# A change to a kernel

A Trainium2 kernel in raw Bass. Each change is traced through the code before it is run; then its result is given, and at the end why.

## The inputs

From the reference program:

~~~python
D_MODEL = 1024
BATCH = 1
SEQ = 256
DEPTH = 1
HEAD_DIM = 64
MOBA_HEADS = 4
MOBA_BLOCK = 256
MOBA_TOPK = 3
MOBA_Q_CHUNK = 32
FOX_HEADS = 4
ATTN_Q_BLOCK = 128
CONV_CH = 256
CONV_K = 31
MLA_HEADS = 4
MLA_Q_LORA = 256
MLA_KV_LORA = 128
MLA_NOPE = 64
MLA_ROPE = 32
MLA_V = 64
ROPE_THETA = 10000.0
BRANCH_W = 256
N_BRANCH = 4
N_GROUPS = 4
EXPERTS_PER_GROUP = 8
N_EXPERTS = N_GROUPS * EXPERTS_PER_GROUP
TOPK_IN_GROUP = 2
EXPERT_FF = 256
MOE_ROW_BLOCK = 128
NORM_EPS = 1e-6
NEG_INF = -1e30
MOBA_W = MOBA_HEADS * HEAD_DIM
FOX_W = FOX_HEADS * HEAD_DIM
IN_COLS = 3 * MOBA_W + 3 * FOX_W + FOX_HEADS + 2 * CONV_CH + MLA_Q_LORA + MLA_KV_LORA + MLA_ROPE
kernel_name = "hybrid_moba_fox_conv_mla_hmoe"
_drawn_inputs = setup_inputs
def setup_inputs(seed: int = 0) -> dict:
    key = jax.random.key(seed)
    ks = jax.random.split(key, 26)
    f32 = jnp.float32
    nrm = lambda k, shape, sc: jax.random.normal(k, shape, f32) * sc
    L = DEPTH
    return {
        "x": nrm(ks[0], (BATCH, SEQ, D_MODEL), 1.0),
        "norm1_g": 1.0 + nrm(ks[1], (L, D_MODEL), 0.02),
        "w_in": nrm(ks[2], (L, D_MODEL, IN_COLS), D_MODEL ** -0.5),
        "b_forget": 4.0 + nrm(ks[3], (L, FOX_HEADS), 0.5),
        "conv_w": nrm(ks[4], (L, CONV_K, CONV_CH), CONV_K ** -0.5),
        "conv_b": nrm(ks[5], (L, CONV_CH), 0.02),
        "conv_ln_g": 1.0 + nrm(ks[6], (L, CONV_CH), 0.02),
        "conv_ln_b": nrm(ks[7], (L, CONV_CH), 0.02),
        "mla_gq": 1.0 + nrm(ks[8], (L, MLA_Q_LORA), 0.02),
        "mla_wuq": nrm(ks[9], (L, MLA_Q_LORA, MLA_HEADS * (MLA_NOPE + MLA_ROPE)), MLA_Q_LORA ** -0.5),
        "mla_gkv": 1.0 + nrm(ks[10], (L, MLA_KV_LORA), 0.02),
        "mla_wukv": nrm(ks[11], (L, MLA_KV_LORA, MLA_HEADS * (MLA_NOPE + MLA_V)), MLA_KV_LORA ** -0.5),
        "w_gate": nrm(ks[12], (L, N_BRANCH, D_MODEL, D_MODEL), D_MODEL ** -0.5),
        "b_gate": nrm(ks[13], (L, N_BRANCH, D_MODEL), 0.02),
        "w_branch": nrm(ks[14], (L, N_BRANCH, BRANCH_W, D_MODEL), BRANCH_W ** -0.5),
        "w_out": nrm(ks[15], (L, D_MODEL, D_MODEL), D_MODEL ** -0.5),
        "norm2_g": 1.0 + nrm(ks[16], (L, D_MODEL), 0.02),
        "w_router_group": nrm(ks[17], (L, D_MODEL, N_GROUPS), D_MODEL ** -0.5),
        "b_router_group": nrm(ks[18], (L, N_GROUPS), 0.01),
        "w_router_expert": nrm(ks[19], (L, D_MODEL, N_EXPERTS), D_MODEL ** -0.5),
        "b_router_expert": nrm(ks[20], (L, N_EXPERTS), 0.01),
        "w_exp_gate": nrm(ks[21], (L, N_EXPERTS, D_MODEL, EXPERT_FF), D_MODEL ** -0.5),
        "w_exp_up": nrm(ks[22], (L, N_EXPERTS, D_MODEL, EXPERT_FF), D_MODEL ** -0.5),
        "w_exp_down": nrm(ks[23], (L, N_EXPERTS, EXPERT_FF, D_MODEL), EXPERT_FF ** -0.5),
        "final_g": 1.0 + nrm(ks[24], (D_MODEL,), 0.02),
    }
def setup_inputs(seed=0):
    import zlib
    import numpy as np
    out = dict(_drawn_inputs(seed))
    spreads = {}
    factors = {'conv_ln_b': 15.98,
     'mla_gq': 3.167,
     'mla_gkv': 4.641,
     'b_gate': 3.142,
     'b_router_group': 14.304,
     'b_router_expert': 27.202,
     'final_g': 23.252,
     'b_forget': 24.696,
     'conv_b': 5.073,
     'conv_ln_g': 8.0,
     'norm2_g': 4.47}
    for name, (base, spread) in spreads.items():
        noise = np.random.default_rng([zlib.crc32(name.encode()), seed]).standard_normal(out[name].shape)
        drawn = base * np.exp(spread * noise) if base else spread * noise
        out[name] = __import__('jax').numpy.asarray(drawn.astype(out[name].dtype))
    for name, factor in factors.items():
        out[name] = (out[name] * factor).astype(out[name].dtype)
    return out
~~~

## The kernel

This version passes the check below. Parts that the changes do not touch are left out, as marked.

~~~python
from contextlib import ExitStack
import numpy as np
import concourse.bass as bass
from concourse import mybir
F32 = mybir.dt.float32
F32R = mybir.dt.float32r
I32 = mybir.dt.int32
ALU = mybir.AluOpType
ACT = mybir.ActivationFunctionType
AXX = mybir.AxisListType.X
P = 128
D = 1024
T = 256
TT = T // P
KD = D // P
HD = 64
HEADS = 4
NE = 32
EG = 8
NG = 4
# ... lines 21 to 24 left out
QUAD = 4
STEP_SLOTS = 256
STATIC = 8
WIDE = 16
CAP_WIDE, CAP_NARROW = 64, 32
STEP_FROM = (0, 4, 16, 8, 12, 24)
# ... lines 31 to 33 left out
RING = 20
OVER_CAP = 128
TILE_LAG = 2
MAX_UNITS = 16
# ... lines 38 to 43 stand in the diff
NRAW = 3
PARTW = 4 * 260
NPART = 4
W_IN_UNITS = [("cq", 2052, 2308), ("ckv", 2308, 2468), ("fox_v", 1280, 1540), ("fox_q", 768, 1024),
# ... lines 48 to 99 left out
def trunk_kernel(nc, A, out):
    ctx = ExitStack()
    with ctx:
# ... lines 103 to 109 left out
        names = """params_in ident_in tables_in norm_in wmla_in bias_in router_in
# ... lines 111 to 113 left out
            cq_step
            ckv_step krope_sb kpe_ps kpe_ready
            wrot_ready zeros_ready consts_ready mla_ps mla_evac rope_mul
# ... lines 117 to 123 stand in the diff
            redone out_ready stored router_chain sel_part sel_chain step_chain x_chain acc_ready order_chain wsel_part
            slot_weight wsel_ready over_moved warm""".split()
        s = type("Semaphores", (), {n: ctx.enter_context(nc.semaphore(n)) for n in names})
# ... lines 127 to 144 left out
        XH = sb("act_hi", [P, KD * T], F32R)
        XL = sb("act_lo", [P, KD * T], F32R)
        WHL = sb("w_parts", [P, 2, NPART * PARTW], F32R)
        WH, WL = WHL[:, 0, :], WHL[:, 1, :]
        H = sb("residual", [P, TT, D])
        M = sb("merged_t", [P, KD * T])
        SEL = sb("select", [P, TT, STEP_SLOTS], F32R)
# ... lines 152 to 156 left out
        def carver(area_ap, size):
            used = [0]
            def carve(n, start=None):
                if start is not None:
                    used[0] = start
                a = area_ap[:, used[0]:used[0] + n]
                used[0] += n
                assert used[0] <= size, used[0]
                return a
            carve.used = lambda: used[0]
            return carve
# ... lines 168 to 184 left out
        def tab(name, rows=slice(0, P)):
            a, b = TAB[name]
            return TABS[rows, a:b] if b <= NKEEP else MTABS[rows, a - NKEEP:b - NKEEP]
        ident = tab("ident")
        tri = tab("tri")
        ones_mat = tri[:, P:2 * P]
# ... lines 191 to 216 left out
        RANK = mo(TT * NE).rearrange("p (t e) -> p t e", t=TT)
# ... lines 218 to 240 left out
                      both(words[:, EXTRA_AT:EXTRA_AT + 2 * SLOT])]
        LATE, EXTRA = 2 * 8, 2 * 9
        def ring_slot(r):
# ... lines 244 to 255 stand in the diff
        PAR = vv(NROWS)
        HPAR = vv(4)
        G1 = vv(KD)
        FG_COLS = G1
        G2 = vv(KD)
        BF = vv(HEADS)
        BR = vv(36)
        SS = vv(2)
        RS = vv(2)
# ... lines 265 to 274 left out
        HGB = vv(32)
        kept = carver(PAR[:, 2:NROWS], NROWS - 2)
        POS, KEPT_OG, KEPT_OE1, KEPT_OE2 = kept(NE), kept(TT * NG), kept(TT * EG), kept(TT * EG)
        CNT = HGB
        UNITS_OF = BR[:, 0:1 + MAX_UNITS]
        gap = (EXTRA_AT - MISC_AT) // 2
        LIST = alias("expert_list", "w_parts", MISC_AT, gap, I32)
# ... lines 282 to 291 left out
        bank = [ctx.enter_context(nc.psum_tensor(f"bank{i}", [P, 512], F32)) for i in range(8)]
        PA, PB, BRB, S0, S1, PT, PV, MISC = bank
        OUT = (S0, S1, PT, PV)
        HT = (PA, PB, BRB, MISC)
# ... lines 296 to 308 left out
        def unit_dma(n):
            raw = RAW[n % NRAW]
            if n < NIN:
                _, a, b = W_IN_UNITS[n]
# ... lines 313 to 327 left out
        def part(w, q, cols=slice(0, 1024)):
            at = (q % NPART) * PARTW
# ... lines 330 to 351 left out
        def tiles(n, pair):
            at = STEP_FROM[n]
# ... lines 354 to 356 left out
        LOADS = []
# ... lines 358 to 367 left out
        def given_back(i):
            _, kind, g = LOADS[i - RING]
# ... lines 370 to 377 left out
        def y_part(low, half):
            return YP[:, low, half * 512:half * 512 + 512]
        def y_bank(pair, half, gathering):
            return STEP_Y if half == 0 or (pair == 1 and gathering) else SPARE
        def turned_bank(n, pair):
            return TURNED if pair else HIDDEN if isinstance(n, int) and n == 0 else SPARE
        PAIRS = [(3, 0), (3, 1), (1, 0), (1, 1), (0, 0), (0, 1)]
        block = ctx.enter_context(nc.Block())
        def f32(ap):
            return ap.bitcast(F32)
        def stripes(ap):
            return ap.rearrange("p (q k) -> p k q", k=KD)
        def by_k(ap):
            return ap.rearrange("p (k q) -> p k q", k=KD)
        @block.sync
        def _(sp):
            for t in range(TT):
                sp.dma_start(H[:, t, :], x_v[:, t, :]).then_inc(x_tile_in[t], 16)
            def load_unit(n):
                if n >= NRAW:
                    sp.wait_ge(s.w_lo, 2 * (n - NRAW) + 2)
                dst, src = unit_dma(n)
                if n:
                    sp.dma_start(dst, src).then_inc(raw_in[n % NRAW], 16)
                else:
                    sp.dma_start(dst[:, :, 0:P], src[:, :, 0:P]).then_inc(s.first_half, 16)
                    sp.dma_start(dst[:, :, P:2 * P], src[:, :, P:2 * P]).then_inc(raw_in[n % NRAW], 16)
            def load_branch(g):
                if g >= NRAW:
                    sp.wait_ge(s.branch_ps, g - NRAW + 1)
                dst, src = branch_dma(g)
                sp.dma_start(dst, src).then_inc(branch_in[g % NRAW], 16)
# ... lines 410 to 413 left out
            for n in range(UNITS):
# ... lines 415 to 425 left out
                if n == NRAW:
                    sp.dma_start(BF, A["b_forget"][0].partition_broadcast(P)).then_inc(s.bias_in, 16)
                    sp.dma_start(BR[:, 0:4], A["b_router_group"][0].partition_broadcast(P)).then_inc(s.bias_in, 16)
                    sp.dma_start(BR[:, 4:36], A["b_router_expert"][0].partition_broadcast(P)).then_inc(s.bias_in, 16)
# ... lines 430 to 439 left out
                    sp.dma_start(G2, A["norm2_g"][0].rearrange("(p k) -> p k", k=KD)).then_inc(s.router_in, 16)
# ... lines 441 to 449 left out
            for t in range(TT):
                sp.dma_start(H[:, t, :], x_v[:, t, :]).then_inc(x_tile_in[t], 16)
            sp.wait_ge(s.merged, NGATE - 4)
            sp.wait_ge(s.x_split, KD)
            sp.dma_start(FG_COLS, A["final_g"].rearrange("(p k) -> p k", k=KD)).then_inc(s.router_in, 16)
            sp.dma_start(WR[:, :, 0:NG], A["w_router_group"][0].rearrange("(p k) n -> p k n", k=KD)).then_inc(s.router_in, 16)
            sp.dma_start(WR[:, :, NG:36], A["w_router_expert"][0].rearrange("(p k) n -> p k n", k=KD)).then_inc(s.router_in, 16)
            for i, n in ((8, UNITS - 3), (9, UNITS - 2), (10, UNITS - 1)):
                sp.wait_ge(s.w_lo, 2 * n + 2)
                load_expert(i, LOADS[i][0])
# ... lines 460 to 469 stand in the diff
                if kind == 0:
                    sp.wait_ge(s.gate_ps, g + 1)
                elif kind == 1:
# ... lines 473 to 481 left out
            for i in ISSUE[static:]:
                position, kind, _ = LOADS[i]
# ... lines 484 to 499 left out
            count = sp.value_load(LIST[0:1, NE:NE + 1], min_val=0, max_val=MAX_OVER)
            with sp.If(count > 0):
                with sp.Fori(0, count) as j:
                    sp.wait_ge(s.hid_ps, j * 2 + GROUPS)
                    sp.wait_ge(s.y_ps, j * 4 + 2 * GROUPS)
                    for u in range(2):
                        e = sp.value_load(LIST[0:1, bass.ds(j * 2 + (NE + 1 + u), 1)], min_val=0, max_val=NE - 1)
                        for kind, slot in ((0, 2 * u), (1, 2 * u + 1), (2, 4 + u)):
                            sp.dma_start(ring_slot(slot), (e_gate, e_up, e_down)[kind][e]).then_inc(exp_in[slot], 16)
# ... lines 509 to 515 left out
        def _(pool):
# ... lines 517 to 525 left out
            for g in range(NGATE):
                wb = BRAW[g % NRAW].rearrange("p (j n) -> p j n", j=2)
                pool.wait_ge(s.branch_w_hi, g + 1)
                nc.gpsimd.tensor_tensor(BWL[g % NRAW], wb, f32(BWH[g % 2]), ALU.subtract).then_inc(s.branch_w_lo, 1)
                if g % 4 == 0:
# ... lines 531 to 536 stand in the diff
            act.dma_start(G1, A["norm1_g"][0].rearrange("(p k) -> p k", k=KD)).then_inc(s.norm_in, 16)
            def root(dst, total, count):
                return nc.scalar.activation(dst, total, ACT.Sqrt, bias=EPSV, scale=1.0 / count)
            def warm_roots():
# ... lines 541 to 543 left out
            for t in range(TT):
                act.wait_ge(x_tile_in[t], 16)
                nc.scalar.activation(M[:, t * D:(t + 1) * D], H[:, t, :], ACT.Square, accum_out=SS[:, t:t + 1]).then_inc(s.sumsq, 1)
                act.wait_ge(s.sumsq, t + 1)
                root(RS[:, t:t + 1], SS[:, t:t + 1], D).then_inc(s.xroot, 1)
# ... lines 549 to 579 left out
            def attend(p):
                b, hp = PAIRS[p]
                for h in range(2):
# ... lines 583 to 585 left out
                    nc.scalar.activation((PTS, PTS2)[h], (PT, MISC)[h][:, 0:384], ACT.Copy).then_inc(s.pt_sb, 1)
                act.wait_ge(s.pv_ps, 2 * p + 2)
                nc.scalar.activation(YT[b][:, hp, :], PV[:, 0:T], ACT.Copy).then_inc(s.attn_ready, 1)
            def projection(n):
# ... lines 590 to 593 left out
                if kind.endswith("q"):
                    nc.scalar.activation(flat(Q[b]), pb[:, :], ACT.Copy).then_inc(s.proj_evac, 1)
# ... lines 596 to 626 left out
            for n in range(NIN + NGATE + 1):
# ... lines 628 to 644 left out
                if n == 2:
                    act.wait_ge(s.part_done, 4)
                    nc.scalar.activation(CKV, PB[:, 0:T], ACT.Copy)
                    nc.scalar.activation(TMPB[:, 0:T], PB[:, 0:T], ACT.Square).then_inc(s.ckv_step, 1)
# ... lines 649 to 659 left out
                if n == 6:
                    act.wait_ge(s.part_done, 12)
                    act.wait_ge(s.kpe_ps, 1)
                    nc.scalar.activation(TMPB, PB[:, :], ACT.Copy).then_inc(s.conv_a_sb, 1)
# ... lines 664 to 667 left out
                if n == 10:
                    act.wait_ge(s.part_done, 20)
                    nc.scalar.activation(VM[:, 0, :], PB[:, 0:T], ACT.Copy)
                    nc.scalar.activation(VM[:, 1, :], MISC[:, 0:T], ACT.Copy).then_inc(s.proj_evac, 1)
# ... lines 672 to 696 left out
            for t in range(TT):
                act.wait_ge(s.h_ready, 2 * t + 2)
                nc.scalar.activation(XL[:, t * D:(t + 1) * D], H[:, t, :], ACT.Square, accum_out=SS[:, t:t + 1])\
                    .then_inc(s.h_sq, 1)
                def residual_root():
                    act.wait_ge(s.h_sq, t + 1)
                    root(RS[:, t:t + 1], SS[:, t:t + 1], D).then_inc(s.h_root, 1)
                def residual_hi():
# ... lines 705 to 721 stand in the diff
            nc.scalar.activation(RB[:, 18:20], RB[:, 16:18], ACT.Exp).then_inc(s.router_exp, 1)
            def tanh_gate(n, pair):
                after(act, s.hid_ps, n * 2 + pair + 1)
# ... lines 725 to 732 left out
            def take_gathered(n, b, src):
                after(act, s.gather_ps, n * 4 + b + 1)
                for k in (2 * b, 2 * b + 1):
                    nc.scalar.activation(M[:, k * T:(k + 1) * T], src[:, (k % 2) * T:(k % 2 + 1) * T], ACT.Copy,
                                         scale=G2[:, k:k + 1]).then_inc(s.xe_ready, 1)
# ... lines 738 to 760 left out
            act.wait_ge(s.router_in, 64)
# ... lines 762 to 766 left out
            count = act.value_load(LIST[0:1, NE:NE + 1], min_val=0, max_val=MAX_OVER)
# ... lines 768 to 779 left out
            nc.scalar.activation(LAST_Y[:, 0, :], HIDDEN[:, :], ACT.Copy, scale=WS[:, 1:2]).then_inc(s.y_hi, 1)
# ... lines 781 to 785 left out
            nc.scalar.activation(LAST_Y2[:, 0:T], STEP_Y[:, 0:T], ACT.Copy, scale=WS[:, 1:2]).then_inc(s.y_hi, 1)
            act.wait_ge(s.half_added, 2)
            square(1, 0, SS).then_inc(s.final_sq, 1)
            with act.If(count > 0):
# ... lines 790 to 793 left out
                act.wait_ge(s.o_ps, count * 4 + 2 * GROUPS)
# ... lines 795 to 813 left out
        def _(dve):
# ... lines 815 to 910 left out
            for n in range(NIN + NGATE + 1):
# ... lines 912 to 936 left out
                if n == 2:
# ... lines 938 to 940 left out
                    V.tensor_tensor(TMPB[64:128, T:2 * T], PB[64:128, T:2 * T],
                                    tab("kcs", slice(64, 128)), ALU.mult).then_inc(s.krope_sb, 1)
                if n == 4:
                    dve.wait_ge(s.fox_ln, 1)
                    V.scalar_tensor_tensor(FLOG.rearrange("p t h -> p (t h)"), FW[:, 0:8], 0.0, FW[:, 24:32], ALU.min,
                                           ALU.subtract).then_inc(s.fox_ready, 1)
# ... lines 947 to 950 left out
                    V.tensor_tensor(TMPA[:, 0:T], PT[:, 0:T], tab("cos"), ALU.mult).then_inc(s.rope_mul, 1)
                    V.tensor_tensor(TMPA[:, T:2 * T], PT[:, T:2 * T], tab("sin"), ALU.mult).then_inc(s.rope_mul, 1)
# ... lines 953 to 961 left out
                    V.tensor_copy(VMLA.rearrange("p t c -> p (t c)"), BRB[:, :]).then_inc(s.mla_evac, 1)
                if n == 5:
                    dve.wait_ge(s.kpe_ps, 1)
                    for h in range(HEADS):
                        at = rope_row(h)
# ... lines 967 to 971 left out
                    for h in range(HEADS):
                        at = 64 * (h % 2)
# ... lines 974 to 1015 left out
            def residual(t):
                dve.wait_ge(x_tile_in[t], 32)
                for half in range(2):
                    dve.wait_ge(s.tile_done, 2 * t + half + 1)
                    c = slice(half * 512, half * 512 + 512)
                    V.tensor_tensor(H[:, t, c], H[:, t, c], OUT[2 * t + half][:, :], ALU.add).then_inc(s.h_ready, 1)
# ... lines 1022 to 1043 stand in the diff
                ins.then_inc(s.router_chain, 1)
                dve.wait_ge(s.router_chain, rc[0])
            rb = carver(RB, 320)
            GD = rb(8).rearrange("p (t g) -> p t g", t=TT)
            GE = rb(8).rearrange("p (t g) -> p t g", t=TT)
            DM = rb(2)
            EX2 = rb(2)
            one = lambda: rb(2)
# ... lines 1052 to 1060 stand in the diff
            OE1, OE2 = (v.rearrange("p (t e) -> p t e", t=TT) for v in (KEPT_OE1, KEPT_OE2))
            O32 = all_()
            def spread(v, n):
# ... lines 1064 to 1112 stand in the diff
                rlink(V.reduce_sum(PG, GE, AXX))
                rlink(V.reciprocal(PG, PG))
                rlink(V.tensor_scalar(W1, EX2, 1.0, None, ALU.add))
                rlink(V.reciprocal(W1, W1))
                rlink(V.tensor_tensor(WGT[:, 0, :], W1, PG, ALU.mult))
                rlink(V.tensor_tensor(WGT[:, 1, :], WGT[:, 0, :], EX2, ALU.mult))
# ... lines 1119 to 1130 left out
            index = tab("iota")[:, 0:NE]
            def across(v):
                return v.unsqueeze(1).to_broadcast([P, NE, NE])
            def down_to(v):
# ... lines 1135 to 1144 stand in the diff
                V.tensor_scalar(KEY[:, 0:STATIC], below(STATIC), -1000.0, -92000.0, ALU.mult, ALU.add).then_inc(s.key_ready, 1)
            def order_places():
                dve.wait_ge(s.columns_ps, 1)
# ... lines 1148 to 1181 left out
            def overflow_list(n):
# ... lines 1183 to 1185 left out
                work = words(4 * NE)
# ... lines 1187 to 1200 left out
                for c in range(0, MAX_UNITS, 4):
                    done = work.rearrange("p (u e) -> p u e", u=4)
                    unit = tab("iota")[:, c:c + 4].unsqueeze(2).to_broadcast([P, 4, NE])
                    olink(V.tensor_tensor(done, unit, POS.unsqueeze(1).to_broadcast([P, 4, NE]), ALU.is_ge))
                    olink(V.reduce_sum(UNITS_OF[:, 1 + c:5 + c], done, AXX))
                olink(V.tensor_scalar(UNITS_OF[:, 1:1 + MAX_UNITS], UNITS_OF[:, 1:1 + MAX_UNITS], NE - 1.0, None, ALU.min))
                olink(V.scalar_tensor_tensor(key[:, 0:MAX_OVER], tab("iota")[:, 0:MAX_OVER], 2.0,
# ... lines 1208 to 1220 stand in the diff
                for t in range(TT):
                    V.tensor_tensor(WSEL[:, t, :].rearrange("p (e c) -> p e c", e=QUAD),
                                    f32(SEL[:, t, :]).rearrange("p (e c) -> p e c", e=QUAD),
                                    WT[:, t, n * QUAD:(n + 1) * QUAD].unsqueeze(2).to_broadcast([P, QUAD, CAP_WIDE]), ALU.mult)\
                        .then_inc(s.wsel_ready, 1)
            def place(n, part, place):
                after(dve, s.wselt_ps, n * 2)
                after(dve, s.gather_ps, n * 4)
                slot = tab("iota")[:, 0:STEP_SLOTS]
                for t in range(TT):
                    V.tensor_scalar(SEL[:, t, :], slot, place(0, t), None, ALU.is_equal).then_inc(s.sel_part, 1)
# ... lines 1232 to 1235 left out
                    V.tensor_scalar(WSEL2, slot, place(1, t), WGT[:, 1, t:t + 1], ALU.is_equal, ALU.mult).then_inc(s.wsel_part, 1)
                    after(dve, s.sel_part, part * 2 + t + 1)
                    V.scalar_tensor_tensor(SEL[:, t, :], slot, place(1, t), f32(SEL[:, t, :]), ALU.is_equal, ALU.add)\
                        .then_inc(s.sel_chain, 1)
                    after(dve, s.wsel_part, part * 4 + 2 * t + 2)
                    V.tensor_tensor(WSEL[:, t, :], WSEL[:, t, :], WSEL2, ALU.add).then_inc(s.wsel_ready, 1)
            def y_low(n, pair, half, gathering=False):
                after(dve, s.y_hi, n * 4 + 2 * pair + half + 1)
                V.scalar_tensor_tensor(y_part(1, half), y_bank(pair, half, gathering)[:, :],
                                       WS[:, pair:pair + 1], f32(y_part(0, half)),
                                       ALU.mult, ALU.subtract).then_inc(s.y_split, 1)
# ... lines 1247 to 1257 left out
            def slot_weights(n, pair):
                after(dve, s.wselt_ps, n * 2 + pair + 1)
                V.reduce_max(WS[:, pair:pair + 1], TURNED[:, 0:T], AXX).then_inc(s.slot_weight, 1)
# ... lines 1261 to 1273 left out
                y_low(n, 1, 1, select_next is not None)
                if select_next is not None:
                    slot_weights(n + 1, 0)
# ... lines 1277 to 1290 stand in the diff
            slot_weights(0, 0)
            hidden(0, 1)
            slot_weights(0, 1)
# ... lines 1294 to 1307 left out
            count = dve.value_load(LIST[0:1, NE:NE + 1], min_val=0, max_val=MAX_OVER)
# ... lines 1309 to 1311 left out
            V.tensor_tensor(DIAGONAL.rearrange("p (q k) -> p q k", k=KD), ident.unsqueeze(2).to_broadcast([P, P, KD]),
                            FG_COLS.unsqueeze(1).to_broadcast([P, P, KD]), ALU.mult).then_inc(s.diagonal_ready, 1)
# ... lines 1314 to 1344 left out
            for t in range(TT):
                dve.wait_ge(s.final_root, t + 1)
                V.reciprocal(RS[:, t:t + 1], RS[:, t:t + 1]).then_inc(s.final_rstd, 1)
# ... lines 1348 to 1351 left out
        def _(pe):
# ... lines 1353 to 1406 left out
            def scores(p):
# ... lines 1408 to 1418 left out
                for qt in range(2):
# ... lines 1420 to 1422 left out
                    for h in range(2):
                        r = slice(64 * h, 64 * h + 64)
                        ins = mm((S0, S1)[h][:, c], Q[b][r, hp, q], KB[b][r, 2 * hp + h, 0:n], start=(qt == 0), stop=not extra,
                                 skip_group_check=True)
# ... lines 1427 to 1464 left out
            tri0 = tri[:, 0:P]
# ... lines 1466 to 1575 left out
            def out_part(m, t):
# ... lines 1577 to 1579 left out
                for half in range(2):
                    c = slice(half * 512, half * 512 + 512)
                    dst = OUT[2 * t + half][:, :]
# ... lines 1583 to 1585 left out
                    if m == KD - 1:
                        ins.then_inc(s.tile_done, 1)
# ... lines 1588 to 1597 left out
            for t in range(TT):
                pe.wait_ge(s.h_ready, 2 * t + 2)
                h_t = H[:, t, :].rearrange("p (q k) -> p q k", k=KD)
                for k in range(KD):
                    ins = transpose(HT[2 * t + k // 4][:, (k % 4) * P:(k % 4 + 1) * P], h_t[:, :, k])
# ... lines 1603 to 1614 stand in the diff
                    mm(bank[b][:, 0:columns], M[:, 0:P], M[:, 0:columns], start=True, stop=True)
# ... lines 1616 to 1625 stand in the diff
            mm(S0[:, 0:NE], ones_mat, o32[:, 1, :], start=False, stop=True).then_inc(s.total_ps, 1)
            keep_awake(0, 1, T)
            xe = M[:, :].rearrange("p (k c) -> p k c", k=KD)
            xh4 = XH[:, :].rearrange("p (t k q) -> p t k q", t=TT, k=KD)
            xl4 = XL[:, :].rearrange("p (t k q) -> p t k q", t=TT, k=KD)
            def gather_part(n, b):
# ... lines 1632 to 1635 left out
                if b >= 2:
                    pe.wait_ge(s.xe_ready, n * 8 + 2 * b - 2)
                for k in (2 * b, 2 * b + 1):
                    dst = gather_bank(n, b)[:, (k % 2) * T:(k % 2 + 1) * T]
# ... lines 1640 to 1661 left out
            def order_lists():
                pe.wait_ge(s.places_ready, 2)
                mm(STEP_Y[0:1, 96:96 + NE], COLUMNS[0:NE, 1:2], PLACES[0:NE, 1, :], start=True, stop=True)
                mm(STEP_Y[:, 128:128 + NE], ones_mat[0:NE, :], PLACES[0:NE, 2, :], start=True, stop=True).then_inc(s.rows_ps, 1)
            def hidden(n, pair):
                if n:
                    after(pe, s.hid_ready, n * 2 + pair)
                if pair == 0 and n:
                    pe.wait_ge(s.xe_ready, n * 8 + KD)
                for up, signal in enumerate((s.gate_ps, s.hid_ps)):
                    for position, _, _ in tiles(n, pair):
                        arrived(position, up)
                    if n == 0 and pair and up:
# ... lines 1675 to 1682 stand in the diff
                            x = xe[:, k, pair * P + at:pair * P + at + width]
                            w = ring_slot(LOAD_OF[position, up] % RING)[:, k * FF:(k + 1) * FF]
                            ins = mm(hidden_bank(n, pair)[at:at + width, up * FF:(up + 1) * FF], x, w,
                                     start=(k == 0), stop=(k == KD - 1), skip_group_check=True)
                    ins.then_inc(signal, 1)
            def over_hidden(n, pair, j):
                pe.wait_ge(s.hid_ready, n * 2 + pair)
                pe.wait_ge(s.xe_ready, n * 8 + KD)
                for slot in (2 * pair, 2 * pair + 1):
                    pe.wait_ge(exp_in[slot], j * 16 + 16 * (ring_loads(slot) + 1))
# ... lines 1693 to 1729 left out
            def last_step(n):
# ... lines 1731 to 1738 left out
                mm(SPARE[:, :], ones_mat, DIAGONAL[:, 512:D], start=True, stop=True).then_inc(s.final_g_ps, 1)
# ... lines 1740 to 1753 left out
                for t in range(TT):
                    lhs = SELT[:, 1, t * P:(t + 1) * P]
                    mm(ACC[2 * t][:, :], lhs, LAST_Y[:, 0, :], start=False, stop=False, skip_group_check=True)
                    mm(ACC[2 * t][:, :], lhs, LAST_Y[:, 1, :], start=False, stop=True, skip_group_check=True).then_inc(s.half_added, 1)
# ... lines 1758 to 1824 left out
                down(0, 1, 1, True)
            def first_gather(k):
                return bank[k // 2][:, (k % 2) * T:(k % 2 + 1) * T]
# ... lines 1828 to 1834 stand in the diff
                        ins = mm(first_gather(k), parts[:, t, k, :], SEL[:, t, :], start=(t == 0 and low == 0 and k % 2 == 0),
                                 stop=(t == TT - 1 and low == 1), skip_group_check=True)
                        if t == TT - 1 and low and k % 2:
                            ins.then_inc(s.gather_ps, 1)
# ... lines 1839 to 1841 left out
            count = pe.value_load(LIST[0:1, NE:NE + 1], min_val=0, max_val=MAX_OVER)
# ... lines 1843 to 1881 left out
~~~

## The check

Each version is built for the chip and then run in the instruction-level simulator with its race detector on. The run must end, and the outputs must be finite and agree with the reference within bounds. A version can fail by a data race, a semaphore race, a deadlock, NaN or inf, wrong values, a read of memory that it has not written, or a refusal by the build. The simulator fills memory that was never written with NaN and refuses most reads of bytes that still belong to an earlier tile.

## Change 1, to the kernel above

~~~diff
--- before.py
+++ after.py
@@ -38,6 +38,7 @@
 MAX_OVER = MAX_UNITS // 2
 AWAKE = 5
 FAR = 8192.0
+SMALLEST = float(np.finfo(np.float32).tiny)
 SLOT = 2 * D
 RAWW = 8 * 256
 BRW = 2 * 256
@@ -117,7 +118,7 @@
             fox_f fox_exp fox_ln fox_ready fox_ps cum_ready
             score_ps conv_a_sb logit_ready row_max neg_max prob_exp prob_ready pt_ps pt_sb pv_ps attn_ready
             branch_w_hi branch_w_lo branch_x_hi branch_x_lo gate_t merged tmp_mul merge_hi merge_split
-            tile_done h_ready wr_ready h_sq h_root h_rstd hs_hi hs_split hst_ps hst_sb_act hst_sb_dve logits_ps router_exp
+            tile_done h_ready wr_ready h_sq h_root h_rstd hs_hi hs_split hst_ps hst_sb_act dve_copies logits_ps router_exp router_tables
             rank_ps total_ps counts_sb sel_ready gather_ps xe_ready key_ready columns_ps places_ready rows_ps order_ready over_ready
             wselt_ps selt_sb hid_ps gate_ps hid_t hid_ready hidt_ps hidt_sb y_ps y_hi y_split o_ps
             last_first_half last_quarter last_ps half_added diagonal_ready final_g_ps final_g_ready final_sq final_root final_rstd first_half_out
@@ -244,12 +245,18 @@
             return RING_PAIRS[r // 2][:, r % 2, :]
         ro = carver(last(0), SLOT)
         WR = ro(KD * 36).rearrange("p (k n) -> p k n", k=KD)
+        WRP = ro(KD * 64).rearrange("p (k n) -> p k n", k=KD)
         rt = carver(alias("router_words", "w_parts", Y_AT, D, F32), D)
-        RB_O32 = 20 + 9 * 2 + 2 * 8 + 8 * 16 + 64
+        RB_O32 = 20 + 6 * 2 + 8 + 7 * 16 + 64
         LG = rt(72).rearrange("p (t n) -> p t n", t=TT)
         RB = rt(320)
         KEY = rt(NE)
         COLS = rt(2)
+        BOTH_HALVES = rt(36)
+        EARLIER = rt(EG * EG).rearrange("p (a b) -> p a b", a=EG)
+        HALF_LOGITS = rt(TT * P)
+        lg = carver(HALF_LOGITS, TT * P)
+        ABOVE, BEATEN = (lg(TT * EG * EG).rearrange("p (t a b) -> p t a b", t=TT, a=EG) for _ in range(2))
         PAIRWISE = alias("router_pairs", "w_parts", Y_AT + D, D, F32).rearrange("p (a b) -> p a b", a=NE)
         PLACES, COLUMNS, KEY_ROW = PAIRWISE, COLS, KEY[0:1, :]
         vv = carver(VEC[:, :], 258)
@@ -460,10 +467,10 @@
             sp.wait_ge(s.tile_done, 2 * TT)
             for i in (11, 12, 13, 14, 15, EXTRA):
                 load_expert(i, LOADS[i][0])
-            sp.wait_ge(s.logits_ps, 1)
+            sp.wait_ge(s.logits_ps, TT + 1)
             load_expert(LATE, LOADS[LATE][0])
             sp.wait_ge(s.acc_ready, 1)
-            sp.wait_ge(s.hs_split, TT)
+            sp.wait_ge(s.hs_split, 2 * TT)
             load_expert(EXTRA + 1, LOADS[EXTRA + 1][0])
             def freed(i):
                 _, kind, g = LOADS[i - RING]
@@ -531,6 +538,15 @@
                     y = YT[BRANCHES[g // 4]]
                     pool.wait_ge(s.branch_x_hi, g // 4 + 1)
                     nc.gpsimd.tensor_tensor(BXL, y, f32(BXH), ALU.subtract).then_inc(s.branch_x_lo, 1)
+            pool.wait_ge(s.tile_done, 1)
+            nc.gpsimd.tensor_tensor(BOTH_HALVES, ident[:, 0:36], ident[:, 64:100], ALU.add).then_inc(s.router_tables, 1)
+            counting = tab("iota")[:, 0:EG]
+            nc.gpsimd.tensor_tensor(EARLIER, counting.unsqueeze(1).to_broadcast([P, EG, EG]),
+                                    counting.unsqueeze(2).to_broadcast([P, EG, EG]), ALU.is_ge).then_inc(s.router_tables, 1)
+            pool.wait_ge(s.router_tables, 2)
+            nc.gpsimd.tensor_scalar(EARLIER, EARLIER, SMALLEST, None, ALU.mult).then_inc(s.router_tables, 1)
+            pool.wait_ge(s.router_in, 64)
+            nc.gpsimd.memset(WRP[:, :, 36:64], 0.0).then_inc(s.router_tables, 1)
         @block.scalar
         def _(act):
             act.dma_start(ident, A["tables"][:, 0:P]).then_inc(s.ident_in, 16)
@@ -705,17 +721,14 @@
                     act.wait_ge(s.h_rstd, t + 1)
                     nc.scalar.activation(by_k(XH[:, t * D:(t + 1) * D]), stripes(H[:, t, :]), ACT.Copy, scale=RS[:, t:t + 1])\
                         .then_inc(s.hs_hi, 1)
-                def transposed():
-                    act.wait_ge(s.hst_ps, 2 * t + 1)
-                    nc.scalar.activation(M[:, 2 * t * 512:(2 * t + 1) * 512], HT[2 * t][:, :], ACT.Copy).then_inc(s.hst_sb_act, 1)
+                residual_root()
+                residual_hi()
                 if t == 0:
-                    residual_root()
-                    residual_hi()
-                    transposed()
-                else:
-                    transposed()
-                    residual_root()
-                    residual_hi()
+                    for part in range(3):
+                        act.wait_ge(s.hst_ps, part + 1)
+                        nc.scalar.activation(M[:, part * 512:(part + 1) * 512], HT[part][:, :], ACT.Copy).then_inc(s.hst_sb_act, 1)
+            act.wait_ge(s.total_ps, 1)
+            nc.scalar.activation(CNT, S0[:, 0:NE], ACT.Copy).then_inc(s.counts_sb, 1)
             act.wait_ge(s.router_exp, 1)
             nc.scalar.activation(RB[:, 8:16], RB[:, 0:8], ACT.Exp).then_inc(s.router_exp, 1)
             act.wait_ge(s.router_exp, 3)
@@ -1022,22 +1035,23 @@
             def residual_rstd(t):
                 dve.wait_ge(s.h_root, t + 1)
                 V.reciprocal(RS[:, t:t + 1], RS[:, t:t + 1]).then_inc(s.h_rstd, 1)
-            def residual_t(t):
-                dve.wait_ge(s.hst_ps, 2 * t + 2)
-                V.tensor_copy(M[:, (2 * t + 1) * 512:(2 * t + 2) * 512], HT[2 * t + 1][:, :]).then_inc(s.hst_sb_dve, 1)
+            def residual_lo(t, half):
+                dve.wait_ge(s.hs_hi, t + 1)
+                k = slice(half * KD // 2, (half + 1) * KD // 2)
+                V.scalar_tensor_tensor(by_k(XL[:, t * D:(t + 1) * D])[:, k, :], stripes(H[:, t, :])[:, k, :], RS[:, t:t + 1],
+                                       f32(by_k(XH[:, t * D:(t + 1) * D]))[:, k, :], ALU.mult, ALU.subtract).then_inc(s.hs_split, 1)
             residual(0)
             dve.wait_ge(s.router_in, 64)
-            V.tensor_tensor(WR, WR, G2.unsqueeze(2).to_broadcast([P, KD, 36]), ALU.mult).then_inc(s.wr_ready, 1)
+            V.tensor_tensor(WRP[:, :, 0:36], WR, G2.unsqueeze(2).to_broadcast([P, KD, 36]), ALU.mult).then_inc(s.wr_ready, 1)
             residual_rstd(0)
             residual(1)
-            residual_t(0)
-            residual_t(1)
+            residual_lo(0, 0)
+            dve.wait_ge(s.hst_ps, 4)
+            V.tensor_copy(M[:, 3 * 512:4 * 512], HT[3][:, :]).then_inc(s.dve_copies, 1)
+            residual_lo(0, 1)
+            dve.wait_ge(s.logits_ps, TT)
+            V.tensor_copy(HALF_LOGITS, S0[:, 0:TT * P]).then_inc(s.dve_copies, 1)
             residual_rstd(1)
-            def residual_lo(t):
-                dve.wait_ge(s.hs_hi, t + 1)
-                V.scalar_tensor_tensor(by_k(XL[:, t * D:(t + 1) * D]), stripes(H[:, t, :]), RS[:, t:t + 1],
-                                       f32(by_k(XH[:, t * D:(t + 1) * D])), ALU.mult, ALU.subtract).then_inc(s.hs_split, 1)
-            residual_lo(0)
             rc = [0]
             def rlink(ins):
                 rc[0] += 1
@@ -1052,9 +1066,9 @@
             grp = lambda: rb(8).rearrange("p (t g) -> p t g", t=TT)
             exl = lambda: rb(16).rearrange("p (t e) -> p t e", t=TT)
             all_ = lambda: rb(64).rearrange("p (t g e) -> p t g e", t=TT, g=NG)
-            GMAX, PG, GI, I1, I2, M1, M2, W1, W2 = (one() for _ in range(9))
-            GC, OG = grp(), grp()
-            EIN, EIN2, E1, E2, OE1, OE2, O8, W8 = (exl() for _ in range(8))
+            GMAX, PG, M1, M2, W1, W2 = (one() for _ in range(6))
+            GC = grp()
+            EIN, EIN2, E1, E2, RIVALS, O8, W8 = (exl() for _ in range(7))
             EALL = all_()
             assert rb.used() == RB_O32
             OG = KEPT_OG.rearrange("p (t g) -> p t g", t=TT)
@@ -1064,49 +1078,45 @@
                 return v.unsqueeze(2).to_broadcast([P, TT, n])
             def below(n):
                 return tab("down")[:, 0:n]
-            def first_of_max(index, values, top, work, n):
-                for t in range(TT):
-                    V.scalar_tensor_tensor(work[:, t], values[:, t], top[:, t:t + 1], below(n), ALU.is_ge, ALU.mult)\
-                        .then_inc(s.router_chain, 1)
-                rc[0] += TT
-                dve.wait_ge(s.router_chain, rc[0])
-                rlink(V.tensor_reduce(index, work, AXX, ALU.min))
-            def one_hot(dst, index, n):
-                return V.tensor_tensor(dst, below(n).unsqueeze(1).to_broadcast([P, TT, n]), spread(index, n), ALU.is_equal)
+            def beaten(count, values, n):
+                above, marks = ABOVE[:, :, 0:n, 0:n], BEATEN[:, :, 0:n, 0:n]
+                rlink(V.tensor_tensor(above, values.unsqueeze(2).to_broadcast([P, TT, n, n]),
+                                      values.unsqueeze(3).to_broadcast([P, TT, n, n]), ALU.subtract))
+                rlink(V.tensor_tensor(marks, above, EARLIER[:, 0:n, 0:n].unsqueeze(1).to_broadcast([P, TT, n, n]), ALU.is_ge))
+                rlink(V.reduce_sum(count, marks, AXX))
             def outer(dst, a8):
                 return V.tensor_tensor(dst, OG.unsqueeze(3).to_broadcast([P, TT, NG, EG]),
                                        a8.unsqueeze(2).to_broadcast([P, TT, NG, EG]), ALU.mult)
-            dve.wait_ge(s.logits_ps, 1)
+            dve.wait_ge(s.logits_ps, TT + 1)
             dve.wait_ge(s.h_rstd, TT)
             for t in range(TT):
-                V.scalar_tensor_tensor(LG[:, t, :], S0[:, t * 36:(t + 1) * 36], RS[:, t:t + 1], BR, ALU.mult, ALU.add)\
+                V.scalar_tensor_tensor(LG[:, t, :], S0[:, TT * P + t * 36:TT * P + (t + 1) * 36], RS[:, t:t + 1], BR, ALU.mult, ALU.add)\
                     .then_inc(s.router_chain, 1)
             rc[0] += TT
             dve.wait_ge(s.router_chain, rc[0])
-            rlink(V.reduce_max(GMAX, LG[:, :, 0:NG], AXX))
-            first_of_max(GI, LG[:, :, 0:NG], GMAX, GC, NG)
-            rlink(one_hot(OG, GI, NG))
+            dve.wait_ge(s.router_tables, 3)
+            beaten(GC, LG[:, :, 0:NG], NG)
+            rlink(V.tensor_scalar(OG, GC, 1.0, None, ALU.is_lt))
             rlink(V.tensor_tensor(EALL, LG[:, :, NG:36].rearrange("p t (g e) -> p t g e", g=NG),
                                   OG.unsqueeze(3).to_broadcast([P, TT, NG, EG]), ALU.mult))
             rlink(V.reduce_sum(EIN, EALL.rearrange("p t g e -> p t e g"), AXX))
-            rlink(V.reduce_max(M1, EIN, AXX))
-            first_of_max(I1, EIN, M1, E1, EG)
-            rlink(one_hot(OE1, I1, EG))
-            rlink(V.scalar_tensor_tensor(EIN2, OE1, -3e38, EIN, ALU.mult, ALU.add))
-            rlink(V.reduce_max(M2, EIN2, AXX))
-            first_of_max(I2, EIN2, M2, E2, EG)
-            for t in range(TT):
-                V.scalar_tensor_tensor(O8[:, t], below(EG), I2[:, t:t + 1], OE1[:, t], ALU.is_equal, ALU.add)\
-                    .then_inc(s.router_chain, 1)
-            rc[0] += TT
-            dve.wait_ge(s.router_chain, rc[0])
+            beaten(RIVALS, EIN, EG)
+            rlink(V.tensor_scalar(O8, RIVALS, 2.0, None, ALU.is_lt))
             outer(O32, O8).then_inc(s.sel_ready, 1)
-            V.tensor_tensor(GD, LG[:, :, 0:NG], spread(GMAX, NG), ALU.subtract).then_inc(s.router_exp, 1)
-            V.tensor_tensor(DM, M2, M1, ALU.subtract).then_inc(s.router_exp, 1)
             dve.wait_ge(s.sel_ready, 1)
-            dve.wait_ge(s.rank_ps, 1)
             o32 = O32.rearrange("p t g e -> p t (g e)")
-            rlink(V.tensor_tensor(RANK, PB[:, 0:2 * NE].rearrange("p (t e) -> p t e", t=TT), o32, ALU.mult))
+            def token_ranks(t):
+                dve.wait_ge(s.rank_ps, t + 1)
+                rlink(V.tensor_tensor(RANK[:, t, :], PB[:, t * NE:(t + 1) * NE], o32[:, t, :], ALU.mult))
+            def differences():
+                rlink(V.reduce_max(GMAX, LG[:, :, 0:NG], AXX))
+                V.tensor_tensor(GD, LG[:, :, 0:NG], spread(GMAX, NG), ALU.subtract).then_inc(s.router_exp, 1)
+                rlink(V.tensor_scalar(OE1, RIVALS, 1.0, None, ALU.is_lt))
+                rlink(V.scalar_tensor_tensor(EIN2, OE1, -3e38, EIN, ALU.mult, ALU.add))
+                rlink(V.reduce_max(M1, EIN, AXX))
+                rlink(V.reduce_max(M2, EIN2, AXX))
+                dve.wait_ge(s.router_exp, 2)
+                V.tensor_tensor(DM, M2, M1, ALU.subtract).then_inc(s.router_exp, 1)
             def router_weights():
                 rlink(V.tensor_tensor(OE2, O8, OE1, ALU.subtract))
                 dve.wait_ge(s.router_exp, 4)
@@ -1135,10 +1145,6 @@
                 return v.unsqueeze(2).to_broadcast([P, NE, NE])
             def tokens(v):
                 return v.unsqueeze(1).to_broadcast([P, TT, NE])
-            def counts():
-                dve.wait_ge(s.total_ps, 1)
-                V.tensor_copy(CNT, S0[:, 0:NE]).then_inc(s.counts_sb, 1)
-                dve.wait_ge(s.counts_sb, 1)
             some = slice(0, NE)
             def order_keys():
                 olink(V.scalar_tensor_tensor(KEY, index, -1.0 / 64, CNT, ALU.mult, ALU.add))
@@ -1208,13 +1214,12 @@
                                              POS[:, NE - 1:NE].to_broadcast([P, MAX_OVER]), ALU.mult, ALU.is_lt))
                 olink(V.reduce_sum(UNITS_OF[:, 0:1], key[:, 0:MAX_OVER], AXX))
                 V.tensor_copy(LIST[0:1, NE:NE + 1 + MAX_UNITS], UNITS_OF[0:1, :]).then_inc(s.over_ready, 1)
-            def quad(n):
+            def quad(n, t):
                 after(dve, s.gather_ps, n * 4)
                 slot = tab("iota")[:, 1:CAP_WIDE + 1].unsqueeze(1).to_broadcast([P, QUAD, CAP_WIDE])
-                for t in range(TT):
-                    V.tensor_tensor(SEL[:, t, :].rearrange("p (e c) -> p e c", e=QUAD),
-                                    RANK[:, t, n * QUAD:(n + 1) * QUAD].unsqueeze(2).to_broadcast([P, QUAD, CAP_WIDE]),
-                                    slot, ALU.is_equal).then_inc(s.sel_chain, 1)
+                V.tensor_tensor(SEL[:, t, :].rearrange("p (e c) -> p e c", e=QUAD),
+                                RANK[:, t, n * QUAD:(n + 1) * QUAD].unsqueeze(2).to_broadcast([P, QUAD, CAP_WIDE]),
+                                slot, ALU.is_equal).then_inc(s.sel_chain, 1)
             def weigh_quad(n):
                 after(dve, s.sel_chain, n * 2 + 2)
                 after(dve, s.wselt_ps, n * 2)
@@ -1277,14 +1282,19 @@
             def select_sorted(n):
                 olink(V.tensor_scalar(AT[:, n], DEST, -1.0 * STEP_SLOTS * n, None, ALU.add))
                 place(n, n - 2, lambda c, t: AT[:, n, c, t:t + 1])
-            quad(0)
-            counts()
-            residual_lo(1)
+            for t in range(TT):
+                token_ranks(t)
+                quad(0, t)
+            for half in range(2):
+                residual_lo(1, half)
+            dve.wait_ge(s.counts_sb, 1)
             order_keys()
+            differences()
             router_weights()
             weigh_quad(0)
             order_places()
-            quad(1)
+            for t in range(TT):
+                quad(1, t)
             order_rows()
             hidden(0, 0)
             hidden_t(0, 0)
@@ -1603,12 +1613,20 @@
                     if k % 4 == 3:
                         ins.then_inc(s.hst_ps, 1)
             pe.wait_ge(s.wr_ready, 1)
+            pe.wait_ge(s.router_tables, 4)
             for t in range(TT):
                 for k in range(KD):
                     if k % 4 == 0:
-                        pe.wait_ge((s.hst_sb_act, s.hst_sb_dve)[k // 4], t + 1)
-                    ins = mm(S0[:, t * 36:(t + 1) * 36], M[:, (t * KD + k) * P:(t * KD + k + 1) * P], WR[:, k, :],
-                             start=(k == 0), stop=(k == KD - 1))
+                        part = 2 * t + k // 4
+                        pe.wait_ge(*((s.hst_sb_act, part + 1) if part < 3 else (s.dve_copies, 1)))
+                    at = 64 * (k % 2)
+                    ins = mm(S0[at:at + 64, t * P:(t + 1) * P], WRP[:, k, :], M[:, (t * KD + k) * P:(t * KD + k + 1) * P],
+                             start=(k < 2), stop=(k >= KD - 2), skip_group_check=True)
+                ins.then_inc(s.logits_ps, 1)
+            pe.wait_ge(s.dve_copies, 2)
+            for t in range(TT):
+                ins = mm(S0[:, TT * P + t * 36:TT * P + (t + 1) * 36], HALF_LOGITS[:, t * P:(t + 1) * P], BOTH_HALVES,
+                         start=True, stop=True)
             ins.then_inc(s.logits_ps, 1)
             def keep_awake(b, count, columns=512):
                 for _ in range(count):
@@ -1616,10 +1634,9 @@
             for i, (t, half) in enumerate(OUT_ORDER):
                 ins = mm(ACC[i][:, :], ident, H[:, t, half * 512:half * 512 + 512], start=True, stop=True)
             ins.then_inc(s.acc_ready, 1)
-            keep_awake(0, 2, T)
             pe.wait_ge(s.sel_ready, 1)
             o32 = RB[:, RB_O32:RB_O32 + TT * NE].rearrange("p (t e) -> p t e", t=TT)
-            mm(PB[:, 0:NE], tri0, o32[:, 0, :], start=True, stop=True)
+            mm(PB[:, 0:NE], tri0, o32[:, 0, :], start=True, stop=True).then_inc(s.rank_ps, 1)
             mm(PB[:, NE:2 * NE], ones_mat, o32[:, 0, :], start=True, stop=False)
             mm(PB[:, NE:2 * NE], tri0, o32[:, 1, :], start=False, stop=True).then_inc(s.rank_ps, 1)
             mm(S0[:, 0:NE], ones_mat, o32[:, 0, :], start=True, stop=False)
@@ -1675,8 +1692,8 @@
                         hidden_t(0, 0)
                     for k in range(KD):
                         if n == 0 and pair == 0:
-                            if not up and k % 2 == 0:
-                                pe.wait_ge(s.xe_ready, k + 2)
+                            if not up:
+                                pe.wait_ge(s.xe_ready, k + 1)
                             if k == 4:
                                 (order_columns, order_lists)[up]()
                         for position, at, width in tiles(n, pair):
@@ -1828,7 +1845,7 @@
             for t in range(TT):
                 pe.wait_ge(s.sel_chain, t + 1)
                 for low, parts in enumerate((xh4, xl4)):
-                    pe.wait_ge((s.hs_hi, s.hs_split)[low], t + 1)
+                    pe.wait_ge(*((s.hs_split, 2 * t + 2) if low else (s.hs_hi, t + 1)))
                     for k in range(KD):
                         if t == 0 and low == 0 and k == 6:
                             pe.wait_ge(s.counts_sb, 1)
~~~

### Trace

1. Hunks in order.
   - Constants and semaphores: `SMALLEST`; `hst_sb_dve` becomes `dve_copies`; `router_tables` is new.
   - Carving: `WRP` (512 words after `WR`), `RB_O32`, `BOTH_HALVES`, `EARLIER`, `HALF_LOGITS` and its overlays `ABOVE` and `BEATEN`.
   - Sync: waits `logits_ps` TT+1 and `hs_split` 2*TT.
   - Pool: builds both tables and zeroes `WRP[:, :, 36:64]`.
   - Scalar: copies three transposed parts, and copies the counts from `S0` to `CNT`.
   - Vector: half-wise `residual_lo`, selection by counting rivals, `token_ranks(t)`, `differences()`, `quad(n, t)`, and the removal of `counts()`.
   - Tensor: logits with the weights stationary, a folding matmul, two `rank_ps` increments, one `keep_awake` removed, finer `xe_ready` waits.

2. Space. `WR` takes 8*36 = 288 words and `WRP` 8*64 = 512, so 800 of 2048. The `rt` area takes 72+320+32+2+36+64+256 = 782 of 1024. `RB_O32` is 20+12+8+112+64 = 216. The carve gives 8+8+2+2, six pairs, one 8, seven 16s and one 64, also 216. `O32` ends at 280 of 320. `ABOVE` and `BEATEN` take 128 words each, exactly the 256 of `HALF_LOGITS`.

3. Pool tables. Can Pool write the `w_parts` alias while tile 1 still reads weights after `tile_done` 1? The code shows 10 input units (`part_done` 20 at n == 10) and 16 gate units, so output parts start at q = 52. Slot q % 4 is then 0 for m = 0 and 4. With `TILE_LAG = 2`, slot 0 would be finished with by then. The value of `Y_AT` and the loop over `out_part` are left out, so this stays open but is consistent with the chosen wait.

4. Pool chain. The first two instructions bring `router_tables` to 2. `pool.wait_ge(s.router_tables, 2)` covers the reread of `EARLIER`. The multiply gives 3 and the memset gives 4. Vector waits for 3, PE for 4. `router_in` totals 64 from G2, FG_COLS and the two router weight loads, so the memset touches the area only after those loads, and columns 36:64 do not meet Vector's 0:36. All operands are in SBUF.

5. Transposed copies. Scalar at t = 0 waits `hst_ps` 1, 2, 3 and copies parts 0 to 2; Vector waits 4 and copies part 3. PE waits `hst_sb_act` 1, 2, 3, then `dve_copies` 1. Is there a cycle? Part 2 needs `h_ready` 4 from `residual(1)`, which Vector issues before `residual_lo(0, 0)`. That one needs `hs_hi` 1, which Scalar issues before the copies. `residual_rstd(1)` needs `h_root` 2, which needs no later Vector work. No cycle.

6. Logits. Each product is [64, 128], even k at partitions 0:64 and odd k at 64:128. `start=(k < 2)` opens each half once. At t = 1 those starts clear bits in the bank, but tile 0's sum is already finished and data stays. Vector copies columns 0:256 after `logits_ps` 2; PE waits `dve_copies` 2 before the fold writes columns 256:328. `BOTH_HALVES[p, n]` is 1 at p = n and p = 64+n, so the fold adds the halves; rows 36:63 are zero from the memset. Vector reads `S0` into `LG` after `logits_ps` 3, and PE rewrites `S0` only after `sel_ready`.

7. Ranking. `EARLIER[a, b]` is tiny for b >= a, else 0, and `above[a, b]` is value b minus value a. An earlier equal value counts as beating; a later one must be larger; the diagonal gives 0 >= tiny, false. For b < a, 0 >= 0 is true. `OG` is count < 1, `O8` is count < 2, `OE1` is count < 1, so ties still go to the first. `ABOVE` overwrites `HALF_LOGITS` after `logits_ps` 3, when PE has read it.

8. `router_exp`. GD makes 1, Scalar's Exp makes 2, Vector waits 2 and DM makes 3, Scalar waits 3 and makes 4, `router_weights` waits 4. Each threshold is met by one order only. Scalar first waits `total_ps`, which needs `sel_ready`; Vector posts that before `differences()`. No deadlock.

9. Counts. Scalar reads `S0[:, 0:NE]` after `total_ps` 1, and PE waits `counts_sb` 1 at k == 6, before the gather enters bank 3, which is `S0`. Vector waits `counts_sb` before `order_keys()`. The wait removed with `counts()` is thus replaced.

10. Split halves. `residual_lo` covers k 0:4, then 4:8. `hs_split` reaches 4; the gather waits 2 then 4, and sync waits 4. Scalar's Square scratch in `XL` precedes `hs_hi` for the same tile.

11. Ranks. PE now issues `mm(PB[:, 0:NE], tri0, o32[:, 0, :], start=True, stop=True).then_inc(s.rank_ps, 1)` and goes straight on to two matmuls into `PB[:, NE:2 * NE]`. Vector's `token_ranks(0)` waits `rank_ps` 1 and reads `PB[:, 0:NE]`. Are the read and the next writes apart? Columns 0:32 and 32:64 are disjoint bytes, but `PB` is one bank and both sides cover all 128 partitions.

12. Does anything order them? No PE wait stands between the first increment and the second or third PB matmul, and Vector needs only value 1. Before the change, `rank_ps` rose once, after the last PB write, so the read followed all three. The Trainium skill's PSUM page says that a TensorE write and a VectorE read in one bank and quadrant collide even at disjoint columns, and that the guard must be by bank. The guard is now missing for t = 0. `token_ranks(1)` waits 2 and is safe.

13. Remaining places. `quad(0, 0)` after `token_ranks(0)` writes `SEL` for tile 0, and the gather waits `sel_chain` t+1. Its tile 0 matmuls come later in PE order and do not remove the overlap. The gather's later write to bank 1, `PB`, might also meet Vector's rank read of tile 1. At t = 0, k = 2 it waits only `sel_chain` 1, posted after `token_ranks(0)`, while `token_ranks(1)` still reads `PB[:, NE:2 * NE]`. These bytes lie inside `first_gather(2)`, columns 0:256. Does a left-out line close this? Directly after the loop, lines 1839 to 1841 are hidden; the printed loop head shows `pe.wait_ge(s.sel_chain, t + 1)` alone.

14. That second place overlaps in bytes. Previously one instruction read both tiles' ranks before either `sel_chain` increment; now tile 1's read is issued after increment 1. At t = 0, low = 0, PE also waits `hs_hi` 1, long since met, and the k == 6 wait comes after bank 1. Nothing orders the PB write with the read of tile 1's ranks.

15. Weighing: selection, spaces and semaphore counts hold. The rank split leaves PB unguarded twice, first as a bank conflict at tile 0, then as a read against an overwriting gather of the same bytes. Both lack order on every schedule. The forecast is a data race, met first at `token_ranks(0)` against PE's second PB matmul.

Verdict before the run: it fails with a data race (chance of passing: 10 in 100).

### Result

The version was refused by the build.

~~~text
AssertionError: tensor_tensor on nc.gpsimd: is_ge with in0 dt.float32, in1 dt.float32 and out dt.float32 has no Pool-engine datapath: with a floating-point out the Pool engine runs only pow, or add, subtract and mult on floating-point inputs (neuron-cc: NCC_IBIR766 "the Pool engine only supports pow/add/subtract/mult for float TensorTensor", or NCC_IXCG966 / NCC_IXCG083 when in0 is a 32- or 64-bit integer); use nc.vector.tensor_tensor
  line 1896, in kernel: trunk_kernel(nc, aps, out)
  line 522, in trunk_kernel: @block.gpsimd
  line 544, in _: nc.gpsimd.tensor_tensor(EARLIER, counting.unsqueeze(1).to_broadcast([P, EG, EG]),
~~~

## Trying a fix

The message refuses `is_ge` on `nc.gpsimd`: in a `tensor_tensor` with a float32 output Pool only runs pow, or add, subtract and mult. Line 544 is the first write of `EARLIER`; step 4 checked its semaphores, not its operation. Vector alone reads `EARLIER` and has waited for `tile_done` 4, so both writes go into its `rlink` chain before `beaten`. Pool keeps two `router_tables` increments, and PE waits for 2. The refusal hid two more faults. PE's new assignment `part = 2 * t + k // 4` makes `part` local to the tensor function, where the helper `part(w, q, cols)` is needed earlier; the number needs another name. Steps 12 and 14 also stand: both rank reads must follow `rank_ps` 2 and precede the first `quad(0, t)`, whose `sel_chain` increment lets the gather into `PB`.

~~~diff
--- before.py
+++ after.py
@@ -541,9 +541,4 @@
             pool.wait_ge(s.tile_done, 1)
             nc.gpsimd.tensor_tensor(BOTH_HALVES, ident[:, 0:36], ident[:, 64:100], ALU.add).then_inc(s.router_tables, 1)
-            counting = tab("iota")[:, 0:EG]
-            nc.gpsimd.tensor_tensor(EARLIER, counting.unsqueeze(1).to_broadcast([P, EG, EG]),
-                                    counting.unsqueeze(2).to_broadcast([P, EG, EG]), ALU.is_ge).then_inc(s.router_tables, 1)
-            pool.wait_ge(s.router_tables, 2)
-            nc.gpsimd.tensor_scalar(EARLIER, EARLIER, SMALLEST, None, ALU.mult).then_inc(s.router_tables, 1)
             pool.wait_ge(s.router_in, 64)
             nc.gpsimd.memset(WRP[:, :, 36:64], 0.0).then_inc(s.router_tables, 1)
@@ -1095,5 +1090,8 @@
             rc[0] += TT
             dve.wait_ge(s.router_chain, rc[0])
-            dve.wait_ge(s.router_tables, 3)
+            counting = tab("iota")[:, 0:EG]
+            rlink(V.tensor_tensor(EARLIER, counting.unsqueeze(1).to_broadcast([P, EG, EG]),
+                                  counting.unsqueeze(2).to_broadcast([P, EG, EG]), ALU.is_ge))
+            rlink(V.tensor_scalar(EARLIER, EARLIER, SMALLEST, None, ALU.mult))
             beaten(GC, LG[:, :, 0:NG], NG)
             rlink(V.tensor_scalar(OG, GC, 1.0, None, ALU.is_lt))
@@ -1107,5 +1105,5 @@
             o32 = O32.rearrange("p t g e -> p t (g e)")
             def token_ranks(t):
-                dve.wait_ge(s.rank_ps, t + 1)
+                dve.wait_ge(s.rank_ps, TT)
                 rlink(V.tensor_tensor(RANK[:, t, :], PB[:, t * NE:(t + 1) * NE], o32[:, t, :], ALU.mult))
             def differences():
@@ -1285,4 +1283,5 @@
             for t in range(TT):
                 token_ranks(t)
+            for t in range(TT):
                 quad(0, t)
             for half in range(2):
@@ -1614,10 +1613,10 @@
                         ins.then_inc(s.hst_ps, 1)
             pe.wait_ge(s.wr_ready, 1)
-            pe.wait_ge(s.router_tables, 4)
+            pe.wait_ge(s.router_tables, 2)
             for t in range(TT):
                 for k in range(KD):
                     if k % 4 == 0:
-                        part = 2 * t + k // 4
-                        pe.wait_ge(*((s.hst_sb_act, part + 1) if part < 3 else (s.dve_copies, 1)))
+                        quarter = 2 * t + k // 4
+                        pe.wait_ge(*((s.hst_sb_act, quarter + 1) if quarter < 3 else (s.dve_copies, 1)))
                     at = 64 * (k % 2)
                     ins = mm(S0[at:at + 64, t * P:(t + 1) * P], WRP[:, k, :], M[:, (t * KD + k) * P:(t * KD + k + 1) * P],
~~~

Vector accepts the comparison, and `rlink` orders comparison, multiply and first reader. With the number called `quarter`, `part` in the tensor function is the helper again. Pool reaches `router_tables` 2, for which PE waits. Both reads of `PB` now follow all rank matmuls and precede `sel_chain` 1. No space is added. Still open is Pool's write of `BOTH_HALVES` after `tile_done` 1, which rests on left-out lines, and any fault that only the simulator shows. Chance of passing: 68 in 100.

The patched version failed with a data race.

~~~text
PsumBankConflict: PSUM bank conflict (core 0): PE WRITE(bank0) and the earlier Activation READ(bank0) both use PSUM bank 0, partitions 0-31, and nothing orders them: the earlier instruction is Activation instruction #220 and engine PE is only synchronized with Activation instructions through #219. Two engines may not access one 2048-byte PSUM bank within the same 32-partition quadrant at the same time, reads included and whether or not their bytes overlap (here partitions 0-127 on Activation and 0-63 on PE): the bank is one single-ported RAM per partition and the hardware does not arbitrate. On trn2 the NEFF runs to completion and NRT reports TRAINIUM_NC_ERROR_TYPE_PSUM_COLLISION (NRT_EXEC_COMPLETED_WITH_ERR, code 1004), a colliding read can return corrupted data and a colliding Activation or DVE write is mostly dropped; measured for every pairing of a PE write, an Activation read or write and a DVE read or write in one block, clean across quadrants and across banks. Order the two with a semaphore wait, or put them on different banks. (neuron-cc's scheduler fences such pairs, in a pa
~~~

### A second try, on top of the first

The first faults are gone: the build passes and the simulator now shows a conflict they hid. PE writes bank 0, partitions 0-63; Activation's read #220 covers 0-127, and PE is ordered only through #219. `first_gather(0)` and `first_gather(1)` are two halves of bank 0, so #219 and #220 are likely the copies that raise `xe_ready` to 1 and 2. PE's write is likely `hidden(0, 0)` at k == 0, 64 partitions of `HIDDEN`. Change 1 lowered its wait from `k + 2` to `k + 1`. A repair must wait for 2 there. The same slip may threaten k == 4, if `order_columns()`, on a left-out line, writes bank 2: it came formerly after `xe_ready` 6, now after 5, with bank 2 half read. Both places regain `k + 2`; the cut message does not bear on this.

~~~diff
--- before.py
+++ after.py
@@ -1693,5 +1693,5 @@
                         if n == 0 and pair == 0:
                             if not up:
-                                pe.wait_ge(s.xe_ready, k + 1)
+                                pe.wait_ge(s.xe_ready, k + 2 if k % 4 == 0 else k + 1)
                             if k == 4:
                                 (order_columns, order_lists)[up]()
~~~

At k == 0 PE waits for both reads of bank 0, and at k == 4 for both of bank 2, as before change 1; later products reuse the already freed hidden bank. The thresholds stay at most 8, all met by copies that need nothing from this loop, so no deadlock is added. The run got as far as the expert stage, which makes an earlier race unlikely. A further fault in later steps would have to come from lines the change barely touches. Chance of passing: 84 in 100.

The patched version passed the check.

The run bears out the wait before bank 0 is rewritten; the patched version was not run on a chip. The wait at k == 4 rests on the left-out `order_columns()`, so its need is a guess, as are the left-out calls of `part` behind try 1's rename. The patch cures the fault. It gives up Pool's share of `EARLIER`, the early rank read and `quad(0, 0)` of tile 0, and the finer waits at k == 0 and k == 4. No run tested the rank edits alone.

## Why change 1 failed

The rule comes from the build message: a Pool `tensor_tensor` with a floating-point output has no comparison. Both inputs are views of `tab("iota")`, and `EARLIER` is carved from `router_words`, declared `F32`. Before the change, the first of equal maxima was found on Vector by `first_of_max`, so no comparison of this kind stood in the printed Pool lines.

The assertion came while the Pool block was being emitted, so no wait or bank access had been simulated. The run of the first try then showed a second fault. Its rule is the one in the Trainium skill's PSUM page: two engines need an order by bank and quadrant, whatever the bytes. Each bank that `first_gather` fills holds the products of two values of k, and is free only when both have been copied out. The old wait for `k + 2` at even k counted whole banks. A wait for `k + 1` protects the operand in `M` that PE reads, but not the bank that PE writes.

On a chip. The build refuses this version, so no program exists and nothing reaches a chip.

The trace in hindsight. Step 4 went wrong. It took the Pool chain, checked semaphore values and closed with "All operands are in SBUF". Memory was checked; whether Pool runs `ALU.is_ge` on float32 was assumed. The new line prints the operator and `F32` stands in the carve. The other printed Pool `tensor_tensor` calls use only `subtract` and `add`, so among the printed lines this was a new operator class for that engine. Step 7 then used the table as if it could be built.

Steps 11 to 14 name two unordered uses of `PB`: PE writing columns 32:64 during the rank read, and the gather at k = 2 overwriting tile 1's ranks. The printed waits support both, but they were not run, and step 15 ranked them above a refusal that comes first. The close of step 12, that `token_ranks(1)` is safe, holds only against the rank matmuls; step 14 shows that the gather can still meet that read. The patched version has neither: both reads wait for `rank_ps` 2 and precede the first `quad(0, t)`.

Step 1 lists the "finer `xe_ready` waits", and no later step weighs them. The first try's run failed with a conflict on bank 0, and the patched version, which restores the wait for 2 at k == 0, passed.

Step 5 also passed over `part = 2 * t + k // 4`, which inside `_(pe)` hides the helper `def part(w, q, ...)`; calls to it there are not printed.

To carry over. When a change adds a Pool `tensor_tensor`, check the ALU operator against the input and output dtypes, not only the memory: a comparison with a floating-point output is refused by the build before any ordering question arises. When a change makes a wait finer, check it against the banks that are rewritten after it, not only against the operands that are read.
